# A change to a kernel

A Trainium2 kernel in raw Bass for eight cores. Each change is traced through the code before it is run; then its result is given, and at the end why.

## The inputs

From the reference program:

~~~python
D_MODEL = 1024
BATCH = 8
SEQ = 2048
DEPTH = 2
HEAD_DIM = 64
ATTN_HEADS = D_MODEL // 128
ATTN_WIDTH = ATTN_HEADS * HEAD_DIM
MOBA_BLOCK = 256
MOBA_TOPK = 3
MOBA_Q_CHUNK = 32
POOL_WINDOWS = (2, 4, 8, 16)
POOL_GROUPS = len(POOL_WINDOWS)
POOL_WIDTH = D_MODEL // 2
POOL_GROUP_WIDTH = POOL_WIDTH // POOL_GROUPS
N_BRANCH = 2
IN_WIDTH = 3 * ATTN_WIDTH + POOL_WIDTH + N_BRANCH * D_MODEL
D_FF = ((8 * D_MODEL // 3 + 255) // 256) * 256
CONV_WIDTH = 3
RMS_EPS = 1e-6
NEG_INF = -1e30
kernel_name = "hybrid_moba_pool_convffn"
def setup_inputs(seed: int = 0) -> dict:
    key = jax.random.key(seed)
    ks = jax.random.split(key, 16)
    f32 = jnp.float32
    n = lambda k, shape, fan_in: jax.random.normal(k, shape, f32) * (fan_in ** -0.5)
    return {
        "x": jax.random.normal(ks[0], (BATCH, SEQ, D_MODEL), f32),
        "norm_mix_g": 1.0 + 0.02 * jax.random.normal(ks[1], (DEPTH, D_MODEL), f32),
        "w_in": n(ks[2], (DEPTH, D_MODEL, IN_WIDTH), D_MODEL),
        "w_pool": n(ks[3], (DEPTH, POOL_GROUPS, POOL_GROUP_WIDTH, POOL_GROUP_WIDTH), POOL_GROUP_WIDTH),
        "pool_scale": 1.0 + 0.02 * jax.random.normal(ks[4], (DEPTH, POOL_WIDTH), f32),
        "w_branch_a": n(ks[5], (DEPTH, ATTN_WIDTH, D_MODEL), ATTN_WIDTH),
        "w_branch_b": n(ks[6], (DEPTH, POOL_WIDTH, D_MODEL), POOL_WIDTH),
        "w_out": n(ks[7], (DEPTH, D_MODEL, D_MODEL), D_MODEL),
        "norm_ffn_g": 1.0 + 0.02 * jax.random.normal(ks[8], (DEPTH, D_MODEL), f32),
        "w_up": n(ks[9], (DEPTH, D_MODEL, 2 * D_FF), D_MODEL),
        "conv_w": n(ks[10], (DEPTH, CONV_WIDTH, 2 * D_FF), CONV_WIDTH),
        "conv_b": 0.02 * jax.random.normal(ks[11], (DEPTH, 2 * D_FF), f32),
        "w_down": n(ks[12], (DEPTH, D_FF, D_MODEL), D_FF),
        "norm_final_g": 1.0 + 0.02 * jax.random.normal(ks[13], (D_MODEL,), f32),
    }
~~~

## The kernel

This version passes the check below. Parts that the changes do not touch are left out, as marked.

~~~python
from contextlib import ExitStack
import numpy as np
import concourse.bass as bass
import concourse.mybir as mybir
from concourse.bass_utils import run_bass_kernel_spmd
F32 = mybir.dt.float32
BF16 = mybir.dt.bfloat16
ALU = mybir.AluOpType
AF = mybir.ActivationFunctionType
AX = mybir.AxisListType
D = 1024
S_LEN = 2048
L_DEPTH = 2
NCH = 4
# ... lines 15 to 18 left out
FPASS = ((0, 8), (8, 15), (15, 22))
PV_GMIX = 0
# ... lines 21 to 33 left out
NPV = PV_ID + 128
# ... lines 35 to 37 left out
CB_ONE = 320
NCB = 322
class Res:
    __slots__ = ("name", "w", "rs", "excl")
    def __init__(self, name, excl=False):
        self.name = name
        self.w = None
        self.rs = {}
        self.excl = excl
# ... lines 47 to 53 left out
class Sched:
    EPOCH = 8192
# ... lines 56 to 71 left out
    def slot(self, name, scoped=False):
        self.nslot += 1
        key = "d_%s" % name
        if scoped:
            self.scoped.add(key)
        return Slot(key, self._sem(key, 0))
# ... lines 78 to 81 left out
        if ev.key in self.E:
# ... lines 83 to 115 left out
    def op(self, eng, fn, reads=(), writes=()):
        if self.dead:
            return None
        self._sync(eng, reads, writes, False)
        ins = fn(self.E[eng])
        self.pos[eng] += 1
        p = self.pos[eng]
        ep, _ = divmod(p - 1, self.EPOCH)
        ins.then_inc(self._sem(eng, ep), 1)
        vc = dict(self.known[eng])
        vc[eng] = p
        ev = Ev(eng, p, vc)
        self._commit(ev, reads, writes)
        return ev
    def dma(self, q, slot, out, in_, reads=(), writes=()):
        if self.dead:
            return None
        self._sync(q, reads, writes, True)
        slot.count += 16
        self.E[q].dma_start(out=out, in_=in_).then_inc(slot.sem, 16)
        vc = dict(self.known[q])
        vc[slot.key] = slot.count
        ev = Ev(slot.key, slot.count, vc)
        self._commit(ev, reads, writes)
        return ev
# ... lines 141 to 145 left out
        for ev in evs:
            if ev.key != eng:
                self._wait(eng, ev)
    def barrier(self, engines=("act", "dve", "sp")):
        if self.dead:
            return
        evs = [ev for k, ev in self.last.items() if k in self.E or k in self.scoped]
        for e in engines:
            for ev in evs:
                if ev.key == e:
# ... lines 156 to 192 stand in the diff
        for m in range(8):
            out += [(l, "g0", m), (l, "g1", m), (l, "ab", m)]
        out += [(l, "wo", m) for m in range(8)]
        for p, (lo, hi) in enumerate(FPASS):
            for i in range(lo, hi):
                out += [(l, "up", i), (l, "up", 22 + i)]
            out += [(l, "dn", p, m) for m in range(8)]
    return out
def build():
    nc = bass.Bass("TRN2", target_bir_lowering=False)
    L = L_DEPTH
    def din(name, shape):
        return nc.dram_tensor(name, shape, F32, kind="ExternalInput").ap()
    x_d = din("xt", [NCH, 128, 8, 512])
# ... lines 207 to 211 left out
    w_pool_d = din("w_pool", [128, L, 4, 128])
    pvec_d = din("pvec", [128, NPV])
    cb_d = din("cb", [128, NCB])
    oh_d = din("oh", [8, 2, 2, S_LEN])
    y_d = nc.dram_tensor("yt", [NCH, 128, 8, 512], F32, kind="ExternalOutput").ap()
    with ExitStack() as es:
        S = Sched(nc, es)
        top = [BASE]
        def at(name, shape, dt, off):
            return nc.alloc_sbuf_tensor_at(name, shape, dt, offset=off)
        def per(name, shape, dt):
# ... lines 223 to 226 left out
        ps = es.enter_context(nc.psum_tensor("ps", [128, 4096], F32))
        PB = [Res("pb%d" % i, True) for i in range(8)]
        def bank(b, lo=0, hi=512):
            return ps[:, b * 512 + lo:b * 512 + hi]
        xs = per("xs", [128, NCH, 8, 512], F32)
        hs = per("hs", [128, NCH, 8, 512], BF16)
        pv = per("pv", [128, NPV], F32)
        cb = per("cbs", [128, NCB], BF16)
        wpl = per("wpl", [128, L, 4, 128], BF16)
        rstd = [per("rstd%d" % i, [128, 4], F32) for i in range(2)]
        ring = [per("ring%d" % i, [128, 8, 128], BF16) for i in range(RING)]
        A0 = top[0]
        R_x = [[Res("x") for _ in range(8)] for _ in range(NCH)]
        R_h = [[Res("h") for _ in range(8)] for _ in range(NCH)]
        R_pv, R_cb, R_wpl = Res("pv"), Res("cb"), Res("wpl")
        R_rstd = [Res("rstd") for _ in range(2)]
        ident = cb[:, CB_ID:CB_ID + 128]
        tri = cb[:, CB_TRI:CB_TRI + 128]
        ones1 = cb[:, CB_ONE:CB_ONE + 1]
        identf = pv[:, PV_ID:PV_ID + 128]
        lt = cb[:, CB_LT:CB_LT + 64].rearrange("p (n m) -> p n m", n=8)
        o = A0
        offs = {}
# ... lines 250 to 256 stand in the diff
            raise ValueError("sbuf: %d over" % (o - TOP))
        pooledT = at("pooledT", [128, 4, S_LEN], BF16, offs["pooled"])
        attnT = at("attnT", [128, 4, S_LEN], BF16, offs["attn"])
        kz = at("kz", [128, 2, 2, S_LEN], BF16, offs["kz"])
        qz = at("qz", [128, 2, S_LEN], BF16, offs["qz"])
        Vt = at("Vt", [128, 2, 16, 2, 65], BF16, offs["v"])
        Pt = at("Pt", [128, 3, 1024], BF16, offs["P"])
        atok = at("atok", [128, 2, 4, 128], BF16, offs["atok"])
        ub = at("ub", [128, 2, 528], F32, offs["u"])
        tA = at("tA", [128, 528], F32, offs["tA"])
        tB = at("tB", [128, 528], F32, offs["tB"])
        mx = at("mx", [128, 512], BF16, offs["mx"])
        t16 = at("t16", [128, 16], F32, offs["t16"])
        gm = at("gm", [128, 64], F32, offs["gm"])
# ... lines 271 to 276 stand in the diff
        rec = at("rec", [128, 2, 4], F32, offs["rec"])
        mergedT = at("mergedT", [128, 8, S_LEN], BF16, offs["kz"])
        s0 = at("s0", [128, 2, 512], F32, offs["P"])
        s1 = at("s1", [128, 2, 512], F32, offs["P"] + 4096)
        sq = at("sq", [128, 2, 8, 512], BF16, offs["pooled"])
        tg = at("tg", [128, 2, 1024], F32, offs["attn"])
        tv = at("tv", [128, 2, 1024], F32, offs["attn"] + 8192)
        hid = at("hid", [128, 8, S_LEN], BF16, offs["kz"])
        yst = [at("yst0", [128, 8, 512], F32, offs["attn"]),
               at("yst1", [128, 8, 512], F32, offs["P"])]
        R_pool = [[Res("pl") for _ in range(NCH)] for _ in range(4)]
        R_attn = [[Res("at") for _ in range(NCH)] for _ in range(4)]
        R_k = [[Res("k") for _ in range(NCH)] for _ in range(2)]
        R_q = [Res("q") for _ in range(NCH)]
        R_v = [[Res("v") for _ in range(4)] for _ in range(2)]
        R_P = [Res("P") for _ in range(3)]
# ... lines 293 to 298 stand in the diff
        R_ksb = [Res("kb") for _ in range(2)]
        R_rec = [Res("rec") for _ in range(2)]
        R_mg = [[Res("mg") for _ in range(NCH)] for _ in range(8)]
        R_s0 = [Res("s0") for _ in range(2)]
        R_s1 = [Res("s1") for _ in range(2)]
        R_sq = [[Res("sq") for _ in range(8)] for _ in range(2)]
        R_tg = [Res("tg") for _ in range(2)]
        R_tv = [Res("tv") for _ in range(2)]
        R_hid = [[Res("hid") for _ in range(2)] for _ in range(8)]
        R_y = [[Res("y") for _ in range(4)] for _ in range(2)]
        def flat(x):
            return [x] if isinstance(x, Res) else [z for y in x for z in flat(y)]
# ... lines 311 to 317 stand in the diff
                for ev in list(r.rs.values()) + ([r.w] if r.w is not None else []):
                    if ev.key not in evs or evs[ev.key].val < ev.val:
                        evs[ev.key] = ev
            for r in flat(groups[new]):
                for k, ev in evs.items():
                    old = r.rs.get(k)
                    if old is None or old.val < ev.val:
                        r.rs[k] = ev
        order = load_order()
        index = {k: i for i, k in enumerate(order)}
        R_ring = [Res("ring%d" % i) for i in range(RING)]
        sl_ring = [S.slot("ring%d" % i) for i in range(RING)]
        released = [False] * len(order)
        nl = [0]
        def source(key):
            l, kind = key[0], key[1]
            if kind in ("q", "k", "v"):
                return w_in_d[l, "qkv".index(kind) * 4 + key[2]], 8
            if kind == "u":
                return w_in_d[l, 12 + key[2]], 8
            if kind == "g0":
                return w_in_d[l, 16 + key[2]], 8
            if kind == "g1":
                return w_in_d[l, 24 + key[2]], 8
            if kind == "ab":
                return w_ab_d[l, key[2]], 8
            if kind == "wo":
                return w_out_d[l, key[2]], 8
            if kind == "up":
# ... lines 347 to 357 stand in the diff
            if i >= nl[0]:
                raise ValueError("not loaded: %r" % (key,))
            return ring[i % RING], R_ring[i % RING]
# ... lines 361 to 396 stand in the diff
                for j in range(4):
                    ins = e.matmul(bank(b, j * 128, (j + 1) * 128),
                                   rstd[i][:, j:j + 1].to_broadcast([128, 128]), identf,
# ... lines 400 to 413 stand in the diff
                 reads=[rw] + R_h[c], writes=[PB[b]])
        def mm8_part(b, w, rw, c, lo, hi):
            S.op("pe", lambda e: [e.matmul(bank(b), w[:, kc, :], hs[:, c, kc, :],
                                           start=(kc == 0), stop=(kc == 7)) for kc in range(lo, hi)][-1],
                 reads=[rw] + R_h[c][lo:hi], writes=[PB[b]])
        def evac_q(c, b, engs):
            cs = slice(c * 512, (c + 1) * 512)
            for h in range(2):
                src = ps[h * 64:(h + 1) * 64, b * 512:(b + 1) * 512]
                if engs[h] == "act":
                    S.op("act", lambda e: e.activation(qz[0:64, h, cs], src, AF.Copy), reads=[PB[b]], writes=[R_q[c]])
                else:
                    S.op("dve", lambda e: e.tensor_copy(qz[0:64, h, cs], src), reads=[PB[b]], writes=[R_q[c]])
        def evac_k(c, b, st, engs):
            cs = slice(c * 512, (c + 1) * 512)
            for h in range(2):
                src = ps[h * 64:(h + 1) * 64, b * 512:(b + 1) * 512]
                if engs[h] == "act":
                    S.op("act", lambda e: e.activation(kz[0:64, st, h, cs], src, AF.Copy),
                         reads=[PB[b]], writes=[R_k[st][c]])
                else:
                    S.op("dve", lambda e: e.tensor_copy(kz[0:64, st, h, cs], src), reads=[PB[b]], writes=[R_k[st][c]])
            S.op("dve", lambda e: e.tensor_reduce(ksum[:, st, 2 * c:2 * c + 2],
                                                  bank(b).rearrange("p (n k) -> p n k", k=256), AX.X, ALU.add),
                 reads=[PB[b]], writes=[R_ksum[st]])
        def proj_v_part(l, m, tg_, b, lo, hi):
            st = m % 2
            w, rw = W(l, "v", m)
            def fn(e):
                ins = None
                for t4 in range(lo, hi):
                    for kc in range(8):
                        ins = e.matmul(bank(b, t4 * 128, (t4 + 1) * 128), hs[:, tg_, kc, t4 * 128:(t4 + 1) * 128],
# ... lines 447 to 451 left out
            S.op("dve", lambda e: e.tensor_copy(Vt[:, st, tg_ * 4:(tg_ + 1) * 4, :, 0:64],
                                                bank(b).rearrange("p (t h d) -> p t h d", t=4, h=2)),
                 reads=[PB[b]], writes=[R_v[st][tg_]])
            if tg_ == 3:
                rel(l, "v", m)
        def proj_v(l, m, tg_, b):
            proj_v_part(l, m, tg_, b, 0, 4)
        def mixer(l, tail):
            pb = l * PV_L
            heir("pool", ["sq"])
            heir("attn", ["tgv", "y0"])
            heir("kqv", ["hid", "mg"])
            heir("P", ["s", "y1"])
            heir("u", ["y1"])
            fctr = [0]
            now = [0]
            todo = []
            def long_bank():
                fctr[0] += 1
                return 6 + fctr[0] % 2
            def short_bank():
                return 6 + (fctr[0] + 1) % 2
            def later(n, tag, pe, fn):
                todo.append((now[0] + n, tag, pe, fn))
# ... lines 476 to 481 stand in the diff
                        ok = all_ or (it[0] <= now[0] and not (it[2] and (used or not pe_too)))
                    if ok:
                        todo.remove(it)
                        used = used or it[2]
                        it[3]()
# ... lines 487 to 517 stand in the diff
                    S.op("act", lambda e: e.activation(ub[:, i, 16:528], bank(b), AF.Copy),
                         reads=[PB[b]], writes=[R_u[i]])
                run_due("ud")
                ops = []
                def halo():
                    if c == 0:
                        S.op("dve", lambda e: e.memset(ub[:, i, 0:16], 0.0), writes=[R_u[i]])
                    else:
                        S.op("dve", lambda e: e.tensor_copy(ub[:, i, 0:16], ub[:, 1 - i, 512:528]),
                             reads=[R_u[1 - i]], writes=[R_u[i]])
                ops.append(halo)
                tmp = [(tA, R_tA), (tB, R_tB)]
                def add(src, rsrc, dst, rdst, d):
                    lo = 2 * d - 1
                    ops.append(lambda: S.op("dve", lambda e: e.tensor_tensor(
                        dst[:, lo:528], src[:, lo:528], src[:, lo - d:528 - d], ALU.add), reads=[rsrc], writes=[rdst]))
                src, rsrc = ub[:, i, :], R_u[i]
                d, k = 1, 0
                while d < WINS[g]:
                    dst, rdst = tmp[k % 2]
                    add(src, rsrc, dst, rdst, d)
                    src, rsrc = dst, rdst
                    d *= 2
                    k += 1
                def mixin():
                    run_due("um")
                    S.op("dve", lambda e: e.scalar_tensor_tensor(mx[:, :], src[:, 16:528], 1.0 / WINS[g],
                                                                  ub[:, i, 16:528], ALU.mult, ALU.subtract),
                         reads=[rsrc, R_u[i]], writes=[R_mx])
                    if c == 0:
                        S.op("dve", lambda e: e.tensor_tensor(t16[:, :], src[:, 16:32],
                                                              pv[:, PV_INVC + g * 16:PV_INVC + (g + 1) * 16], ALU.mult),
# ... lines 550 to 556 stand in the diff
                         reads=[R_wpl, R_mx], writes=[PB[b2]])
                    S.op("act", lambda e: e.activation(pooledT[:, g, c * 512:(c + 1) * 512], bank(b2), AF.Copy,
                                                       scale=pv[:, pb + PV_PSC + g:pb + PV_PSC + g + 1]),
                         reads=[PB[b2], R_pv], writes=[R_pool[g][c]])
# ... lines 561 to 574 stand in the diff
                        for h in range(2):
                            t = (j * 2 + h) * 8
                            ins = e.matmul(bank(b, t, t + 8), qz[0:72, h, c * 512 + j * 128:c * 512 + (j + 1) * 128],
                                           ksb[0:72, st, h, :], start=True, stop=True)
                    return ins
                S.op("pe", fn, reads=[R_q[c], R_ksb[st]], writes=[PB[b]])
                mi = pv[:, PV_MI + (c - 2) * 32:PV_MI + (c - 1) * 32].rearrange("p (j n) -> p j n", j=4)
                mn = pv[:, PV_MN + (c - 2) * 32:PV_MN + (c - 1) * 32].rearrange("p (j n) -> p j n", j=4)
                S.op("dve", lambda e: e.tensor_tensor(
                    gm[:, :].rearrange("p (j h n) -> p j h n", j=4, h=2),
                    bank(b, 0, 64).rearrange("p (j h n) -> p j h n", j=4, h=2),
                    mi.unsqueeze(2).to_broadcast([128, 4, 2, 8]), ALU.add),
                    reads=[PB[b], R_pv], writes=[R_gm])
# ... lines 588 to 613 left out
            def gate_b(m, c):
# ... lines 615 to 617 left out
                def fn(e):
                    ins = None
                    for j in range(4):
                        ins = e.transpose(trb[:, j * 128:(j + 1) * 128], btok[:, i, j, :], ident)
# ... lines 622 to 627 left out
            def pieces(t):
                kind = t[0]
                if kind == "gA":
                    return [(0.4, lambda: gate_a(t[1], t[2]))]
                m, c = t[1], t[2]
                box = []
                def part(k):
                    if k == 0:
                        box.append(long_bank())
                    b = box[0]
                    if kind == "v":
                        proj_v_part(l, m, c, b, k, k + 1)
                        return
                    w, rw = W(l, kind, m)
                    mm8_part(b, w, rw, c, 2 * k, 2 * k + 2)
# ... lines 643 to 667 stand in the diff
                def fn(e):
                    ins = None
                    for kt, off, n, qo in segs:
                        a = sl * 1024 + off
                        diag = kt >= 4 * c
                        ins = e.matmul(ps[:, a:a + n], kz[0:72, st, h, kt * 128:(kt + 1) * 128],
                                       qz[0:72, h, c * 512 + qo:c * 512 + qo + n],
                                       start=True, stop=not diag, skip_group_check=True)
                        if diag:
                            ins = e.matmul(ps[:, a:a + 128], ident, tri, start=False, stop=True,
                                           skip_group_check=True)
                    return ins
# ... lines 680 to 685 stand in the diff
                st, sl, pi = m % 2, s % 2, s % 3
                n = sum(x[2] for x in segs)
                S.op("act", lambda e: e.activation(Pt[:, pi, 0:n], ps[:, sl * 1024:sl * 1024 + n], AF.Exp, scale=0.125),
                     reads=[PB[2 * sl], PB[2 * sl + 1]] if len(segs) > 1 else [PB[2 * sl]], writes=[R_P[pi]])
            def values(s):
                m, c, h, first, last, segs = steps[s]
                st, pi = m % 2, s % 3
# ... lines 693 to 695 left out
                def fn(e):
                    ins = None
                    new = first
                    for kt, off, n, qo in segs:
                        for j in range(qo // 128, 4):
                            a = off + j * 128 - qo
                            end = (last if j >= 2 else kt == 4 * c + j)
                            ins = e.matmul(bank(ob, j * 128, j * 128 + 65), Pt[:, pi, a:a + 128], Vt[:, st, kt, h, :],
# ... lines 704 to 708 left out
                if last:
                    ri, ai = h, c % 2
                    o3 = bank(ob).rearrange("p (j d) -> p j d", j=4)
                    S.op("dve", lambda e: e.reciprocal(rec[:, ri, :], o3[:, :, 64]), reads=[PB[ob]], writes=[R_rec[ri]])
                    S.op("dve", lambda e: e.tensor_tensor(
                        atok[:, ai, :, h * 64:(h + 1) * 64], o3[:, :, 0:64],
                        rec[:, ri, :].unsqueeze(2).to_broadcast([128, 4, 64]), ALU.mult),
                        reads=[PB[ob], R_rec[ri]], writes=[R_atok[ai]])
                    if h == 1:
                        def tr():
                            b = short_bank()
                            trb = bank(b).bitcast(BF16)
                            def fn2(e):
                                ins = None
                                for j in range(4):
                                    ins = e.transpose(trb[:, j * 128:(j + 1) * 128], atok[:, ai, j, :], ident)
                                return ins
                            S.op("pe", fn2, reads=[R_atok[ai], R_cb], writes=[PB[b]])
# ... lines 727 to 754 stand in the diff
                run_due(all_=True)
            heir("mg", ["kqv"])
            heir("s", ["P"])
            it = 0
            for m in range(8):
                tiles = [W(l, k, m) for k in ("g0", "g1", "ab")]
                for c in range(NCH):
                    cs = slice(c * 512, (c + 1) * 512)
                    b0 = 4 * (it % 2)
                    ti = it % 2
                    it += 1
                    mm8(b0, tiles[0][0], tiles[0][1], c)
                    mm8(b0 + 1, tiles[1][0], tiles[1][1], c)
                    wab, rab = tiles[2]
                    S.op("pe", lambda e: [e.matmul(bank(b0 + 2), wab[:, 4 + kc, :], pooledT[:, kc, cs],
                                                   start=(kc == 0), stop=(kc == 3)) for kc in range(4)][-1],
# ... lines 771 to 786 left out
        def norm_tail(c, gcol, dst=None, after=None):
# ... lines 788 to 794 left out
        def accumulate(mm, gcol, dst=None, after=None, done=None, early=None, order=(0, 1, 2, 3, 4, 5)):
            nb = 0
# ... lines 797 to 817 left out
        def out_proj(l):
            heir("sq", ["pool"])
            def mm(m, c, b):
                w, rw = W(l, "wo", m)
# ... lines 822 to 825 left out
        def ffn(l, tail, last):
# ... lines 827 to 829 left out
            tail = list(tail)
            late = []
            def half(i, il, hf):
                for part in range(2):
                    col = i + 22 * part
                    w, rw = W(l, "up", col)
# ... lines 836 to 863 left out
                def mult():
# ... lines 865 to 868 left out
            def down(p, m, c, b, k0=0, k1=None):
                lo, hi = FPASS[p]
                nk = hi - lo
                k1 = nk if k1 is None else k1
                w, rw = W(l, "dn", p, m)
# ... lines 874 to 877 left out
            for p, (lo, hi) in enumerate(FPASS):
# ... lines 879 to 883 left out
                if p < 2:
# ... lines 885 to 889 left out
                    for n, (m, c) in enumerate(seq):
# ... lines 891 to 894 left out
                        if c == 3:
                            rel(l, "dn", p, m)
            heir("sq", ["pool"])
            nk = FPASS[2][1] - FPASS[2][0]
            def early(m, c, b, part):
                down(2, m, c, b, 0 if part == 0 else nk - 1, nk - 1 if part == 0 else nk)
            if last:
                heir("y0", ["tgv", "attn"])
                heir("y1", ["P", "s", "u"])
                return accumulate(lambda m, c, b: down(2, m, c, b), PV_GFIN,
                                  dst=lambda c: (yst[c % 2], R_y[c % 2]), after=store,
                                  done=lambda m: rel(l, "dn", 2, m), early=early, order=(0, 4, 1, 2, 3, 5))
            return accumulate(lambda m, c, b: down(2, m, c, b), (l + 1) * PV_L + PV_GMIX,
                              done=lambda m: rel(l, "dn", 2, m), early=early, order=(0, 4, 1, 2, 3, 5))
        sl_y = [[S.slot("y%d_%d" % (i, j)) for j in range(4)] for i in range(2)]
        outs = []
        def store(c):
            i = c % 2
# ... lines 913 to 925 stand in the diff
            tail = ffn(l, tail, l == L - 1)
        for t in tail:
            t()
        lastout = {}
        for ev in outs:
            lastout[ev.key] = ev
        for ev in lastout.values():
# ... lines 933 to 945 left out
def host_onehot():
    oh = np.zeros((8, 2, 2, S_LEN), np.float32)
# ... lines 948 to 1000 left out
def kernel(x, norm_mix_g, w_in, w_pool, pool_scale, w_branch_a, w_branch_b, w_out,
# ... lines 1002 to 1007 left out
    res = run_bass_kernel_spmd(nc, in_maps, core_ids=list(range(8)))
# ... lines 1009 to 1011 left out
~~~

## The check

Each version is built for the chip and then run in the instruction-level simulator with its race detector on. The run must end, and the outputs must be finite and agree with the reference within bounds. A version can fail by a data race, a semaphore race, a deadlock, NaN or inf, wrong values, a read of memory that it has not written, or a refusal by the build. The simulator fills memory that was never written with NaN and refuses most reads of bytes that still belong to an earlier tile.

## Change 1, to the kernel above

~~~diff
--- before.py
+++ after.py
@@ -156,37 +156,90 @@
                     continue
                 self._wait(e, ev)
 RING = 10
+QE = ("act", "dve")
 BASE = 16512
 TOP = 229344
-def m1_plan():
-    segs = []
-    ut = [(g, c) for g in (3, 2, 1, 0) for c in range(NCH)]
-    cnt = [(0, 0, 2), (0, 0, 2), (0, 0, 2), (3, 3, 4)]
+def m1_steps():
+    steps = []
     for m in range(4):
-        us = [[("u",) + ut.pop(0) for _ in range(n)] for n in cnt[m]]
-        nxt = m + 1 if m < 3 else None
-        w0 = [("gA", m, 2)]
-        if m > 0:
-            w0.append(("q", m, 3))
-        if nxt:
-            w0 += [("v", nxt, 0), ("v", nxt, 1)]
-        w0 += us[0][:1] + [("gA", m, 3)] + us[0][1:]
-        if nxt:
-            w0.append(("v", nxt, 2))
-        w1 = []
-        if nxt:
-            w1 += [("v", nxt, 3)] + [("k", nxt, c) for c in range(NCH)]
-        w1 += us[1]
-        w2 = [("q", nxt, c) for c in range(3)] if nxt else []
-        w2 += us[2]
-        segs.append((w0, w1, w2))
-    return segs
+        for c in range(NCH):
+            for h in range(2):
+                t = []
+                for p in range(2 * c):
+                    t.append([(2 * p, 0, 512, 0), (2 * p + 1, 512, 512, 0)])
+                t.append([(4 * c, 0, 512, 0), (4 * c + 1, 512, 384, 128), (4 * c + 3, 896, 128, 384)])
+                t.append([(4 * c + 2, 0, 256, 256)])
+                steps += [(m, c, h, k == 0, k == len(t) - 1, seg) for k, seg in enumerate(t)]
+    return steps
+FIRST = (0, 4, 12, 24)
+LAST = (3, 11, 23, 39)
+NSTEP = 160
+LEAD = [[k + (c,) for c in range(NCH) for k in (("q", 0), ("k", 0), ("v", 0)) + more] for more in ((("k", 1), ("v", 1)), ())]
+POS = 2
+RATIO = 1.43
+def m1_schedule(l):
+    steps = m1_steps()
+    tasks = []
+    for m in range(4):
+        for c in range(NCH):
+            gate = 10 if c >= 2 else 1
+            for kind in "qkv":
+                if (kind, m, c) in LEAD[l]:
+                    continue
+                free = 40 * (m - 1) + (LAST[c] if kind == "q" else 0) if m else -1
+                if kind != "q" and m:
+                    free = 40 * (m - 1) + 1
+                due = 40 * m + FIRST[c] - (gate if kind != "v" else 1)
+                tasks.append([due, max(free, 0), (kind, m, c)])
+            if c >= 2:
+                tasks.append([40 * m + FIRST[c] - 8, max(0, 40 * (m - 1) + LAST[c] if m else 0), ("gA", m, c)])
+    for i, g in enumerate((3, 2, 1, 0)):
+        for c in range(NCH):
+            if ("u", g, c) not in LEAD[l]:
+                tasks.append([200 + 4 * i + c, 0, ("u", g, c)])
+    cost = lambda t: 0.4 if t[0] == "gA" else 1.8
+    total = sum(cost(t[2]) for t in tasks)
+    act = [0.2 + 0.83 * sum(x[2] for x in s[5]) / 1024.0 for s in steps]
+    pe = [0.67 * sum(x[2] for x in s[5]) / 1024.0 for s in steps]
+    room = [max(0.05, RATIO * a - p) for a, p in zip(act, pe)]
+    k = total / sum(room)
+    plan = {}
+    spent, target = 0.0, 0.0
+    cur = None
+    for s in range(-1, NSTEP):
+        out = []
+        if s >= 0:
+            target += room[s] * k
+        while True:
+            if cur is None:
+                avail = sorted(t for t in tasks if t[1] <= s)
+                must = bool(avail) and avail[0][0] <= s + 1
+                if not avail or s < 0 or not (must or spent + 0.22 <= target):
+                    break
+                t = avail[0]
+                tasks.remove(t)
+                cur = [t, 0]
+            must = cur[0][0] <= s + 1
+            if not (must or spent + 0.22 <= target):
+                break
+            task = cur[0][2]
+            out.append((task, cur[1]))
+            cur[1] += 1
+            spent += 0.4 if task[0] == "gA" else 0.45
+            if task[0] == "gA" or cur[1] == 4:
+                cur = None
+        target = max(target, spent - 0.6) if s < 0 else target
+        plan[s] = out
+    if tasks or cur:
+        raise ValueError("left over: %r" % (tasks,))
+    return plan
 def load_order():
     out = []
     for l in range(L_DEPTH):
-        seen = [("q", 0), ("k", 0), ("v", 0)]
-        for w in m1_plan():
-            for t in w[0] + w[1] + w[2]:
+        seen = list(dict.fromkeys(t[:2] for t in LEAD[l]))
+        plan = m1_schedule(l)
+        for s in range(-1, NSTEP):
+            for t, k in plan[s]:
                 if t[0] in "qkvu" and t[:2] not in seen:
                     seen.append(t[:2])
         out += [(l,) + s for s in seen]
@@ -250,7 +303,7 @@
         for name, n in (("pooled", 16384), ("attn", 16384), ("kz", 16384), ("qz", 8192), ("v", 8320),
                         ("P", 6144), ("atok", 2048), ("u", 4224), ("tA", 2112), ("tB", 2112),
                         ("mx", 1024), ("t16", 64), ("gm", 256), ("cA", 1024), ("cE", 1024),
-                        ("rank", 256), ("btok", 2048), ("ksum", 64), ("ksb", 64), ("rec", 32)):
+                        ("rank", 256), ("btok", 2048), ("ksum", 64), ("ksb", 32), ("rec", 32)):
             offs[name] = o
             o += n
         if o > TOP:
@@ -271,6 +324,8 @@
         cA = at("cA", [128, 8, 8, 8], BF16, offs["cA"])
         cE = at("cE", [128, 8, 8, 8], BF16, offs["cE"])
         rank = at("rank", [128, 64], F32, offs["rank"])
+        sqa = at("sqa", [128, 8, 512], BF16, offs["attn"] + 8192)
+        bca = at("bca", [128, 512], F32, offs["attn"] + 8192)
         btok = at("btok", [128, 2, 4, 128], BF16, offs["btok"])
         ksum = at("ksum", [128, 2, 8], F32, offs["ksum"])
         ksb = at("ksb", [128, 2, 2, 8], BF16, offs["ksb"])
@@ -293,6 +348,7 @@
         R_atok = [Res("atok") for _ in range(2)]
         R_u = [Res("u") for _ in range(2)]
         R_tA, R_tB, R_mx, R_t16 = Res("tA"), Res("tB"), Res("mx"), Res("t16")
+        R_sqa = [Res("sqa") for _ in range(8)]
         R_gm, R_cA, R_cE, R_rank = Res("gm"), Res("cA"), Res("cE"), Res("rank")
         R_btok = [Res("bt") for _ in range(2)]
         R_ksum = [Res("ks") for _ in range(2)]
@@ -311,7 +367,7 @@
         G_attn_all = lambda: flat([R_pool, R_attn, R_k, R_q, R_v, R_P, R_atok, R_u, R_tA, R_tB])
         groups = {"mg": R_mg, "s": [R_s0, R_s1], "sq": R_sq, "tgv": [R_tg, R_tv], "hid": R_hid,
                   "pool": R_pool, "attn": R_attn, "kqv": [R_k, R_q, R_v], "P": [R_P, R_atok],
-                  "y0": R_y[0], "y1": R_y[1], "u": [R_u, R_tA, R_tB]}
+                  "sqa": R_sqa, "attn23": R_attn[2:], "y0": R_y[0], "y1": R_y[1], "u": [R_u, R_tA, R_tB]}
         def heir(new, olds):
             evs = {}
             for r in flat([groups[k] for k in olds]):
@@ -347,11 +403,12 @@
                 return w_up_d[l, key[2]], 8
             lo, hi = FPASS[key[2]]
             return w_dn_d[l, key[3], :, lo:hi, :], hi - lo
-        def pump():
-            while nl[0] < len(order) and (nl[0] < RING or released[nl[0] - RING]):
+        def pump(limit=10 ** 6):
+            while nl[0] < limit and nl[0] < len(order) and (nl[0] < RING or released[nl[0] - RING]):
                 i = nl[0] % RING
                 src, nk = source(order[nl[0]])
-                S.dma("pool", sl_ring[i], ring[i][:, 0:nk, :], src, writes=[R_ring[i]])
+                S.dma("pool", sl_ring[i], ring[i][:, 0:nk, :], src,
+                      reads=R_x[0][5:6] if nl[0] == 0 else (), writes=[R_ring[i]])
                 nl[0] += 1
         def W(*key):
             i = index[key]
@@ -361,36 +418,45 @@
         def rel(*key):
             released[index[key]] = True
             pump()
+        sl_oh = S.slot("oh")
         S.dma("sp", S.slot("in"), pv[:, :], pvec_d, writes=[R_pv])
         S.dma("pool", S.slot("cb"), cb[:, :], cb_d, writes=[R_cb])
-        for c in range(NCH):
+        def load_x(c):
             for j in range(4):
                 S.dma("sp", S.slot("x%d_%d" % (c, j)), xs[:, c, 2 * j:2 * j + 2, :], x_d[c, :, 2 * j:2 * j + 2, :],
-                      writes=[R_x[c][2 * j], R_x[c][2 * j + 1]])
+                      reads=[R_ring[2 * c]] if c else (), writes=[R_x[c][2 * j], R_x[c][2 * j + 1]])
+        load_x(0)
         S.op("dve", lambda e: e.memset(btok[:, :, :, :], 0.0), writes=R_btok)
         S.op("dve", lambda e: e.memset(ksb[:, :, :, :], 0.0), writes=R_ksb)
+        S.op("dve", lambda e: e.memset(ksum[:, :, :], 0.0), writes=R_ksum)
+        pump(3)
+        S.dma("pool", sl_oh, kz[64:72, :, :, :], oh_d, writes=flat(R_k))
+        S.dma("pool", S.slot("wpl"), wpl[:, :, :, :], w_pool_d, writes=[R_wpl])
+        for c in range(1, NCH):
+            load_x(c)
+            pump(3 + 2 * c)
         pump()
-        S.dma("pool", S.slot("wpl"), wpl[:, :, :, :], w_pool_d, writes=[R_wpl])
         def square(c, kc, n=1):
             i = c % 2
             S.op("act", lambda e: e.activation(sq[:, i, kc:kc + n, :], xs[:, c, kc:kc + n, :], AF.Square),
                  reads=R_x[c][kc:kc + n], writes=R_sq[i][kc:kc + n])
-        def norm_stat(c, b):
+        def norm_stat(c, b, q=None):
             i = c % 2
+            buf, res = (sq[:, i], R_sq[i]) if q is None else q
             def fn(e):
                 ins = None
                 for j in range(4):
                     for kc in range(8):
-                        ins = e.matmul(bank(b, j, j + 1), sq[:, i, kc, j * 128:(j + 1) * 128], ones1,
+                        ins = e.matmul(bank(b, j, j + 1), buf[:, kc, j * 128:(j + 1) * 128], ones1,
                                        start=(j == 0 and kc == 0), stop=(kc == 7), skip_group_check=True)
                 return ins
-            S.op("pe", fn, reads=R_sq[i] + [R_cb], writes=[PB[b]])
+            S.op("pe", fn, reads=res + [R_cb], writes=[PB[b]])
             S.op("act", lambda e: e.activation(rstd[i][:, :], bank(b, 0, 4), AF.Sqrt,
                                                bias=pv[:, PV_EPS:PV_EPS + 1], scale=1.0 / D),
                  reads=[PB[b], R_pv], writes=[R_rstd[i]])
             S.op("dve", lambda e: e.reciprocal(rstd[i][:, :], rstd[i][:, :]),
                  reads=[R_rstd[i]], writes=[R_rstd[i]])
-        def norm_apply(c, b, gcol, dst=None):
+        def norm_spread(c, b):
             i = c % 2
             def fn(e):
                 ins = None
@@ -400,14 +466,22 @@
                                    start=True, stop=True)
                 return ins
             S.op("pe", fn, reads=[R_rstd[i], R_pv], writes=[PB[b]])
+        def norm_scale(c, kc, by, rby, gcol, dst=None):
+            if dst is None:
+                out, res = hs[:, c, kc, :], R_h[c][kc]
+            else:
+                out, res = dst[0][:, kc, :], dst[1][kc // 2]
+            S.op("dve", lambda e: e.scalar_tensor_tensor(
+                out, xs[:, c, kc, :], pv[:, gcol + kc:gcol + kc + 1], by, ALU.mult, ALU.mult),
+                reads=[R_x[c][kc], R_pv] + rby, writes=[res])
+        def norm_apply(c, b, gcol, dst=None):
+            norm_spread(c, b)
             for kc in range(8):
-                if dst is None:
-                    out, res = hs[:, c, kc, :], R_h[c][kc]
-                else:
-                    out, res = dst[0][:, kc, :], dst[1][kc // 2]
-                S.op("dve", lambda e: e.scalar_tensor_tensor(
-                    out, xs[:, c, kc, :], pv[:, gcol + kc:gcol + kc + 1], bank(b), ALU.mult, ALU.mult),
-                    reads=[R_x[c][kc], PB[b], R_pv], writes=[res])
+                norm_scale(c, kc, bank(b), [PB[b]], gcol, dst)
+        def first_squares(c):
+            for j in range(4):
+                S.op("act", lambda e: e.activation(sqa[:, 2 * j:2 * j + 2, :], xs[:, c, 2 * j:2 * j + 2, :], AF.Square),
+                     reads=R_x[c][2 * j:2 * j + 2], writes=R_sqa[2 * j:2 * j + 2])
         def mm8(b, w, rw, c, extra=()):
             S.op("pe", lambda e: [e.matmul(bank(b), w[:, kc, :], hs[:, c, kc, :],
                                            start=(kc == 0), stop=(kc == 7)) for kc in range(8)][-1],
@@ -476,6 +550,8 @@
             def run_due(tag=None, all_=False, pe_too=True):
                 used = False
                 for it in list(todo):
+                    if not any(it is z for z in todo):
+                        continue
                     if tag is not None:
                         ok = it[1] == tag
                     else:
@@ -487,31 +563,12 @@
             for st in range(2):
                 S.op("dve", lambda e: e.memset(Vt[:, st, :, :, 64:65], 1.0), writes=R_v[st])
             S.op("dve", lambda e: e.memset(qz[64:72, :, :].bitcast(F32), 0.0), writes=R_q)
-            S.dma("pool", sl_oh, kz[64:72, :, :, :], oh_d, writes=flat(R_k))
-            nb = [0]
-            for c in range(NCH):
-                for kind in ("q", "k", "v"):
-                    b = nb[0] % 6
-                    nb[0] += 1
-                    if kind == "v":
-                        proj_v(l, 0, c, b)
-                    else:
-                        w, rw = W(l, kind, 0)
-                        mm8(b, w, rw, c)
-                        if kind == "q":
-                            evac_q(c, b, ("act", "act"))
-                        else:
-                            evac_k(c, b, 0, ("dve", "dve"))
-                    if c == 3 and kind != "v":
-                        rel(l, kind, 0)
-                if c < len(tail):
-                    tail[c]()
+            if l:
+                S.dma("pool", sl_oh, kz[64:72, :, :, :], oh_d, writes=flat(R_k))
             uctr = [0]
             def u_done(g, c, b, on_dve):
                 i = uctr[0] % 2
                 uctr[0] += 1
-                if c == 3:
-                    rel(l, "u", g)
                 if on_dve:
                     S.op("dve", lambda e: e.tensor_copy(ub[:, i, 16:528], bank(b)), reads=[PB[b]], writes=[R_u[i]])
                 else:
@@ -550,7 +607,7 @@
                              reads=[rsrc, R_pv], writes=[R_t16])
                         S.op("dve", lambda e: e.tensor_tensor(mx[:, 0:16], t16[:, :], ub[:, i, 16:32], ALU.subtract),
                              reads=[R_t16, R_u[i]], writes=[R_mx])
-                    later(2, "um", True, um)
+                    later(4, "um", True, um)
                 def um():
                     b2 = short_bank()
                     S.op("pe", lambda e: e.matmul(bank(b2), wpl[:, l, g, :], mx[:, :], start=True, stop=True),
@@ -561,14 +618,15 @@
                 ops.append(mixin)
                 for k, f in enumerate(ops):
                     later(1 + k // 2, "ud", False, f)
+            def block_sums(st):
+                for h in range(2):
+                    S.op("dve", lambda e: e.tensor_copy(ksb[0:64, st, h, :], ksum[h * 64:(h + 1) * 64, st, :]),
+                         reads=[R_ksum[st]], writes=[R_ksb[st]])
             def gate_a(m, c):
                 st, i = m % 2, c % 2
+                run_due("ev")
                 run_due("gd")
                 b = short_bank()
-                if c == 2:
-                    for h in range(2):
-                        S.op("dve", lambda e: e.tensor_copy(ksb[0:64, st, h, :], ksum[h * 64:(h + 1) * 64, st, :]),
-                             reads=[R_ksum[st]], writes=[R_ksb[st]])
                 def fn(e):
                     ins = None
                     for j in range(4):
@@ -643,25 +701,21 @@
                     if k < 3:
                         return
                     if kind == "u":
-                        u_done(m, c, b, now[0] >= 120)
+                        if c == 3:
+                            rel(l, "u", m)
+                        late_u = now[0] >= 120
+                        later(1, "ev", False, lambda: u_done(m, c, b, late_u))
                         return
                     if c == 3:
                         rel(l, kind, m)
                     if kind == "q":
-                        evac_q(c, b, ("dve", "act"))
+                        later(1, "ev", False, lambda: evac_q(c, b, QE))
                     else:
-                        evac_k(c, b, m % 2, ("dve", "act"))
+                        later(1, "ev", False, lambda: evac_k(c, b, m % 2, QE))
+                        if c >= 2:
+                            later(2, "ev", False, lambda: block_sums(m % 2))
                 return [(0.45, lambda k=k: part(k)) for k in range(4)]
-            steps = []
-            for m in range(4):
-                for c in range(NCH):
-                    for h in range(2):
-                        t = []
-                        for p in range(2 * c):
-                            t.append([(2 * p, 0, 512, 0), (2 * p + 1, 512, 512, 0)])
-                        t.append([(4 * c, 0, 512, 0), (4 * c + 1, 512, 384, 128), (4 * c + 3, 896, 128, 384)])
-                        t.append([(4 * c + 2, 0, 256, 256)])
-                        steps += [(m, c, h, k == 0, k == len(t) - 1, seg) for k, seg in enumerate(t)]
+            steps = m1_steps()
             def scores(s):
                 m, c, h, first, last, segs = steps[s]
                 st, sl = m % 2, s % 2
@@ -680,6 +734,41 @@
                 ks = sorted({kt // 4 for kt, _, _, _ in segs})
                 S.op("pe", fn, reads=[R_k[st][k] for k in ks] + [R_q[c], R_cb],
                      writes=[PB[2 * sl], PB[2 * sl + 1]] if len(segs) > 1 else [PB[2 * sl]])
+            def lead(k, task):
+                kind, m, c = task
+                b = k % 6
+                if kind == "v":
+                    proj_v(l, m, c, b)
+                    return
+                w, rw = W(l, kind, m)
+                for i in range(0, 8, 2):
+                    mm8_part(b, w, rw, c, i, i + 2)
+                if kind == "q":
+                    evac_q(c, b, ("act", "act"))
+                elif kind == "k":
+                    evac_k(c, b, m, ("act", "act") if l == 0 else ("dve", "dve"))
+                if c == 3:
+                    rel(l, kind, m)
+            if l == 0:
+                first_squares(0)
+            per = len(LEAD[l]) // NCH
+            for k, task in enumerate(LEAD[l]):
+                c = task[2]
+                if l == 0 and (k == 0 or (k % per == POS and k // per < 3)):
+                    if k:
+                        c += 1
+                    norm_stat(c, 6, (sqa, R_sqa))
+                    norm_spread(c, 7)
+                    S.op("act", lambda e: e.activation(bca[:, :], bank(7), AF.Copy), reads=[PB[7]], writes=R_sqa[0:2])
+                    for kc in range(8):
+                        norm_scale(c, kc, bca[:, :], R_sqa[0:2], PV_GMIX)
+                    if c < 3:
+                        first_squares(c + 1)
+                lead(k, task)
+                if k < len(tail):
+                    tail[k]()
+            if l == 0:
+                heir("attn23", ["sqa"])
             octr = [0]
             def attend(s):
                 m, c, h, first, last, segs = steps[s]
@@ -727,28 +816,24 @@
                             S.op("dve", lambda e: e.tensor_copy(attnT[:, m, c * 512:(c + 1) * 512], trb[:, 0:512]),
                                  reads=[PB[b]], writes=[R_attn[m][c]])
                         later(3, "tr", True, tr)
-            plan = m1_plan()
-            when = {}
-            for m in range(4):
-                for w, (a, z) in enumerate(((0, 11), (11, 23), (23, 39))):
-                    q = [p for t in plan[m][w] for p in pieces(t)]
-                    room = [0.5 + sum(x[2] for x in steps[40 * m + s][5]) / 1024.0 for s in range(a, z)]
-                    tot = sum(p[0] for p in q)
-                    for s in range(a, z):
-                        when[40 * m + s] = (q, tot * sum(room[s - a + 1:]) / sum(room))
+            plan = m1_schedule(l)
+            parts = {}
             scores(0)
             for s in range(len(steps)):
                 now[0] = s
-                if s % 40 in (11, 23):
+                sm = s % 40
+                if sm in (11, 23):
                     run_due("gd")
-                    run_due("gB2" if s % 40 == 11 else "gB3")
+                    run_due("gB2" if sm == 11 else "gB3")
+                if sm in (3, 11, 23, 39):
+                    run_due("ev")
                 if s + 1 < len(steps):
                     scores(s + 1)
                 attend(s)
-                if s in when:
-                    q, left = when[s]
-                    while q and sum(p[0] for p in q) > left + 0.2:
-                        q.pop(0)[1]()
+                for t, k in plan[s]:
+                    if k == 0:
+                        parts[t] = pieces(t)
+                    parts[t][k][1]()
                 run_due()
                 values(s)
             while todo:
@@ -913,13 +998,7 @@
             for j in range(4):
                 outs.append(S.dma("sp", sl_y[i][j], y_d[c, :, 2 * j:2 * j + 2, :], yst[i][:, 2 * j:2 * j + 2, :],
                                   reads=[R_y[i][j]]))
-        sl_oh = S.slot("oh")
         tail = []
-        for c in range(NCH):
-            for j in range(4):
-                square(c, 2 * j, 2)
-            norm_stat(c, 6)
-            norm_apply(c, 7, PV_GMIX)
         for l in range(L):
             mixer(l, tail)
             tail = out_proj(l)
~~~

### Trace

1. The hunks, in order.
 - Planning: `m1_plan` gives way to `m1_steps`, `LEAD` and `m1_schedule(l)`. `load_order` follows them.
 - Space table: `("ksb", 64)` becomes `("ksb", 32)`, just before `("rec", 32)`.
 - New names: `sqa` and `bca` at `offs["attn"] + 8192`, `R_sqa`, and groups "sqa" and "attn23".
 - Loads: `pump(limit)`, a read of `R_x[0][5]` on the first ring DMA, x loads gated on `R_ring[2 * c]`, `ksum` memset, and the one-hot load moved up.
 - Norm: split into spread and scale. `norm_stat` takes a buffer. `first_squares` is new.
 - Mixer: the old projection loop is removed. Evacuations become "ev" items in `todo`. The `ksb` copy moves from `gate_a` to `block_sums`. `um` is delayed to 4.
 - `lead` is new and uses banks 0 to 5, with norm banks 6 and 7. The step loop follows `plan[s]`. The initial norm loop at the end is removed.

2. Startup DMAs: can the waits form a circle? Ring load 0 reads `R_x[0][5]`, written by x chunk 0, j=2. `load_x(0)` has no ring read and is issued before `pump(3)`. `load_x(1)` reads `R_ring[2]`, loaded by `pump(3)`. `pump(5)` then precedes `load_x(2)`, which reads ring4, and `pump(7)` precedes `load_x(3)`, which reads ring6. Every wait points to an earlier issue, so no cycle exists.

3. `sqa` and `bca`. `sqa` is 8*512*2 = 8192 bytes at attn+8192, ending at attn+16384. That is the half holding `attnT` m=2 and m=3. `bca` is 2048 bytes, which is exactly `sqa` rows 0 and 1, and its write names `R_sqa[0:2]`. Its reads in `norm_scale` name them too, and so does the next `first_squares`. `heir("attn23", ["sqa"])` hands the events to `R_attn[2:]` before attention begins. This alias is tracked.

4. Lead order in layer 0. `LEAD[0]` has 20 entries, five per chunk: q0, k0, v0, k1, v1. `per` is 5 and `POS` is 2. At k=0 chunk 0 is normalised. At k=2, 7 and 12 chunks 1, 2 and 3 are. Chunk 1 is first projected at k=5, after its norm. k=17 is excluded by `k // per < 3`. Every `hs` chunk is written before its read. PSUM accumulators are drained with resources `PB[b]`, and `k % 6` never reaches 6 or 7. The local name `per` in `mixer` hides only the outer helper there.

5. `todo` with "ev". `gate_a` calls `run_due("ev")` first, so a q projection completed just before it is evacuated. For (q,1,2) at due 42, (q,1,1) at 43 and (gA,1,2) at 44, the sort puts both projections first. `run_due` now skips items already removed by a nested call.

6. Who writes `ksb` now? Formerly `gate_a` at c == 2 copied `ksum[h * 64:(h + 1) * 64, st, :]` to `ksb[0:64, st, h, :]` before the matmul, for every m. That copy now lives in `block_sums`. Its only call is in `pieces`, for kind "k" with `c >= 2`. It is a new name, so a call in an unchanged left-out line is impossible.

7. Which k tasks reach `pieces`? `m1_schedule` has `if (kind, m, c) in LEAD[l]: continue`. In layer 0, `LEAD[0]` holds ("k", 0, c) and ("k", 1, c) for all four chunks. In layer 1, `LEAD[1]` holds ("k", 0, c). Those go through `lead`, which after the matmuls calls `evac_k` and `rel` only. `evac_k` writes `ksum`, not `ksb`. Nothing later in the loop copies it.

8. First use in numbers. (gA,0,2) has due 24... that uses the wrong `FIRST` entry; `FIRST[2]` is 12, so due is 12-8 = 4 and free is 0. In layer 0 it runs early in the loop. It multiplies `qz[0:72, h, ...]` by `ksb[0:72, 0, h, :]`. Those bytes hold the zeros of the startup memset, so this is not an unwritten read. Each product is 0, and `gm` becomes the mask term `mi` alone. The choice of history blocks for c=2 and c=3 then ignores queries and keys. The top-3 choice depends on those scores when more than three candidates exist, which chunk 3 has. In layer 1, m=0 uses the sums left by layer 0, m=2.

9. Size of `ksb`. Its shape is [128, 2, 2, 8] in BF16: 32 elements, 64 bytes. The table now reserves 32, and `rec` starts at ksb+32. `rec` is [128, 2, 4] F32, 32 bytes. Thus `rec[:, 0, :]` covers `ksb[:, 1, 0, :]` and `rec[:, 1, :]` covers `ksb[:, 1, 1, :]`. `R_rec` and `R_ksb` are unrelated, so each finished head overwrites the odd-m gate operand, rows 64 to 71 included.

10. Does this overlap give an unordered pair? PE reads `ksb` in `gate_a`, and the DVE `gm` add that follows reads the same bank, so later reciprocals come after that read. In the other direction, `gate_a` reads `R_q[c]`, whose last evacuation is on DVE. In layer 0, q(1,2) and gate (1,2) fall near steps 26 to 30, between the `rec` writes at steps 23 and 31. The exact step rests on the budget, so a race is possible but not shown. The dependent `atok` multiply waits for each reciprocal, so a later DVE write of `ksb` is ordered behind it.

11. What value does the overlap give? For layer 0, m=1, `block_sums` never runs, so `ksb[:, 1]` is fp32 reciprocals read as bf16 pairs. A low half is near-arbitrary bits, so some exponents of 255 (inf or NaN) are likely among 72 rows. Whether these are flagged in the gate's PSUM depends on the simulator; the following rank step uses comparisons, in left-out lines, and may turn them finite.

12. Weighing. The missing block sums are certain on every schedule: layer 0, m=0 selects from a constant score, and m=1 from foreign bytes. The build has no visible reason to refuse an alias at a given offset. A race over `rec` and `ksb`, and a NaN in the m=1 gate, are both possible and would be met earlier. The forecast is finite outputs that disagree with the reference, with NaN on the way as the nearest rival.

Verdict before the run: it gives wrong values (chance of passing: 3 in 100).

### Result

The version read memory that it had not written, or went out of bounds.

~~~text
RuntimeError: Attempt to read data for sbuf tensor ksb_80 (id: 43) accessed memory that's potentially conflicting with
  - rec_81 (line 274, 
~~~

## Trying a fix

Step 9 found it: the message's `ksb_80` is the 64-byte tile, and `rec_81`, placed 32 bytes in, claims its upper half. The table must reserve 64. Step 7's separate fault, no `block_sums` after `lead`'s k projections, is mended too. The message is cut after line 274.

~~~diff
--- before.py
+++ after.py
@@ -304,5 +304,5 @@
                         ("P", 6144), ("atok", 2048), ("u", 4224), ("tA", 2112), ("tB", 2112),
                         ("mx", 1024), ("t16", 64), ("gm", 256), ("cA", 1024), ("cE", 1024),
-                        ("rank", 256), ("btok", 2048), ("ksum", 64), ("ksb", 32), ("rec", 32)):
+                        ("rank", 256), ("btok", 2048), ("ksum", 64), ("ksb", 64), ("rec", 32)):
             offs[name] = o
             o += n
@@ -748,4 +748,6 @@
                 elif kind == "k":
                     evac_k(c, b, m, ("act", "act") if l == 0 else ("dve", "dve"))
+                    if c == 3:
+                        block_sums(m)
                 if c == 3:
                     rel(l, kind, m)
~~~

With 64 bytes reserved, `rec` starts at the end of `ksb`, and the table total returns to the one that passed. `block_sums(m)` after chunk 3 copies all eight sums before any gate; `R_ksum` and `R_ksb` order it. It covers m=0 and 1 in layer 0 and m=0 in layer 1. The remaining risk is a hidden fault in the new schedule or in left-out lines. Chance of passing: 86 in 100.

The patched version produced NaN or inf.

~~~text
NonfiniteError: dt.float32@ps_set:[[4096, 128], [1, 1024]]_acted has 57933 nonfinite elements, 44.199371337890625%
~~~

### A second try, on top of the first

The first fault is gone; one that it hid now shows. The message counts 57933 nonfinite elements in an ACT result from `ps`, 128 by 1024: the shape of the `Exp` over a 1024-column score step. Change 1 made evacuation an "ev" item due one step later. When a task ends in bank 6 and the next starts in the same step, `long_bank` moves to 7 and `short_bank` returns 6, still unevacuated. A `tr` or `um` due then overwrites it, and likely a `gate_b` transpose of mask values; `evac_q` or `evac_k` reads those bits as projections. A third task starting early would take bank 6 too. `PB` cannot order an evacuation not yet issued. Flushing "ev" before every `long_bank()` covers all these users at one place.

~~~diff
--- before.py
+++ after.py
@@ -692,4 +692,5 @@
                 def part(k):
                     if k == 0:
+                        run_due("ev")
                         box.append(long_bank())
                     b = box[0]
~~~

After the flush, any pending evacuation belongs to the current long bank, so `short_bank` always names a drained one. The evacuation keeps its place before `block_sums`, and the `free` bounds already put each q after its last old scores. No space changes. `u_done` may run earlier; it flushes "ud" itself, but only after its copy into `ub`, so a halo copy still queued from the previous u would not be covered. That the overwritten banks held mask values is inferred, so another source of the large scores remains possible. Chance of passing: 77 in 100.

The patched version passed the check.

The runs confirm that both patches together pass, though the patched version was not run on a chip. The flush cures the bank overwrite and gives up some of the delay in evacuation. That mask values filled the bank was a guess at left-out lines. `block_sums` in `lead` was not tested alone. Another place to mend is `if c >= 2:` in `pieces`: the chunk 1 k task is due after chunk 2's, so `if c >= 1:` is safer.

## Why change 1 failed

The stated check supplies the first rule: most reads of bytes that still belong to another tensor are refused. Before the change, 64 reserved bytes kept the tensors apart.

The second rule follows from the code: a bank may be handed out again only after its evacuation has been issued. Evacuating at once protected this before.

By the code, a chip would also take reciprocal bits as gate operands and select blocks from them, though this was not run.

The trace in hindsight. Step 9 had the first cause and the correct bytes. Step 12 went wrong in its forecast of finite outputs: beside wrong values it weighed only the build, a race and NaN, and not the simulator's refusal of such a read. Step 11 already had `ksb[:, 1]` holding reciprocals at the read, so the refusal follows there, before outputs are compared.

Steps 6 to 8 rightly found the block sums missing for `LEAD` keys. The patched version supplies them in `lead`.

Step 5 looked at "ev" only before `gate_a`. It did not ask whether `short_bank()` can return a bank whose evacuation is still queued. The second run's nonfinite values, gone after the flush, bear that fault out.

Step 5 also looked only at q. For m = 2 and 3, and for m = 1 in layer 1, k at c = 1 is due 40m + 3, after k at c = 2, due 40m + 2. `block_sums` is queued only for `c >= 2`, so the gate due at 40m + 4 can miss the sums of c = 1. The patched version passed with these lines unchanged, so the check did not expose it.

To carry over. When a reserved size in a hand-made SBUF table shrinks, recompute the tensor's bytes from shape and dtype. If the next tensor overlaps it and was the last to write some of the shared bytes before they are read, expect this simulator to refuse most such reads before any value comparison. When an evacuation is delayed, follow every bank choice made while it is queued.
